# A change to a kernel

A Trainium2 kernel in raw Bass. Each change is traced through the code before it is run; then its result is given, and at the end why.

## The inputs

From the reference program:

~~~python
D_MODEL = 1024
BATCH = 1
SEQ = 256
DEPTH = 2
DEC_BATCH = 8
DEC_SEQ = 8
PAST_LEN = 1024
PAGE_SIZE = 128
HEAD_DIM = 64
N_MIX_HEADS = D_MODEL // HEAD_DIM
POOL_GROUPS = 4
POOL_WINDOWS = (2, 4, 8, 16)
POOL_GRP = HEAD_DIM
POOL_DIM = POOL_GROUPS * POOL_GRP
POOL_PAST = max(POOL_WINDOWS) - 1
ATT_HEADS = (N_MIX_HEADS - POOL_GROUPS) // 2
ATT_DIM = ATT_HEADS * HEAD_DIM
RET_HEADS = N_MIX_HEADS - POOL_GROUPS - ATT_HEADS
RET_DIM = RET_HEADS * HEAD_DIM
MIX_DIM = POOL_DIM + ATT_DIM + RET_DIM
IN_COLS = POOL_DIM + 3 * ATT_DIM + 4 * RET_DIM
MOBA_BLOCK = 256
MOBA_TOPK = 3
Q_BLOCK = 128
RET_CHUNK = 128
D_FF = ((8 * D_MODEL // 3 + 127) // 128) * 128
EPS = 1e-6
kernel_name = "hybrid_pool_moba_retention_step"
_drawn_inputs = setup_inputs
def setup_inputs(seed: int = 0) -> dict:
    key = jax.random.key(seed)
    ks = jax.random.split(key, 20)
    f32 = jnp.float32
    n_pages = PAST_LEN // PAGE_SIZE
    n_pool = (DEC_BATCH * n_pages * 5 + 3) // 4
    def nrm(k, shape, s):
        return jax.random.normal(k, shape, f32) * s
    page_table = jax.random.permutation(ks[6], n_pool)[:DEC_BATCH * n_pages].reshape(DEC_BATCH, n_pages).astype(jnp.int32)
    return {
        "x_prompt": nrm(ks[0], (BATCH, SEQ, D_MODEL), 1.0),
        "x_sample": nrm(ks[1], (DEC_BATCH, DEC_SEQ, D_MODEL), 1.0),
        "cache_k": nrm(ks[2], (DEPTH, n_pool, PAGE_SIZE, ATT_HEADS, HEAD_DIM), 1.0),
        "cache_v": nrm(ks[3], (DEPTH, n_pool, PAGE_SIZE, ATT_HEADS, HEAD_DIM), 1.0),
        "state_pool": nrm(ks[4], (DEPTH, DEC_BATCH, POOL_PAST, POOL_DIM), 1.0),
        "state_ret": nrm(ks[5], (DEPTH, DEC_BATCH, RET_HEADS, HEAD_DIM, HEAD_DIM), 0.1),
        "page_table": page_table,
        "norm_ffn1": 1.0 + nrm(ks[7], (DEPTH, D_MODEL), 0.02),
        "ffn1_w_in": nrm(ks[8], (DEPTH, D_MODEL, 2 * D_FF), D_MODEL ** -0.5),
        "ffn1_w_out": nrm(ks[9], (DEPTH, D_FF, D_MODEL), D_FF ** -0.5),
        "norm_mix": 1.0 + nrm(ks[10], (DEPTH, D_MODEL), 0.02),
        "w_in": nrm(ks[11], (DEPTH, D_MODEL, IN_COLS), D_MODEL ** -0.5),
        "pool_w": nrm(ks[12], (DEPTH, POOL_GROUPS, POOL_GRP, POOL_GRP), POOL_GRP ** -0.5),
        "pool_scale": 1.0 + nrm(ks[13], (DEPTH, POOL_DIM), 0.1),
        "w_out": nrm(ks[14], (DEPTH, MIX_DIM, D_MODEL), MIX_DIM ** -0.5),
        "norm_ffn2": 1.0 + nrm(ks[15], (DEPTH, D_MODEL), 0.02),
        "ffn2_w_in": nrm(ks[16], (DEPTH, D_MODEL, 2 * D_FF), D_MODEL ** -0.5),
        "ffn2_w_out": nrm(ks[17], (DEPTH, D_FF, D_MODEL), D_FF ** -0.5),
        "norm_final": 1.0 + nrm(ks[18], (D_MODEL,), 0.02),
    }
def setup_inputs(seed=0):
    import zlib
    import numpy as np
    out = dict(_drawn_inputs(seed))
    spreads = {}
    factors = {'norm_ffn1': 3.554, 'norm_final': 8.431, 'pool_scale': 4.111, 'norm_ffn2': 8.0}
    for name, (base, spread) in spreads.items():
        noise = np.random.default_rng([zlib.crc32(name.encode()), seed]).standard_normal(out[name].shape)
        drawn = base * np.exp(spread * noise) if base else spread * noise
        out[name] = __import__('jax').numpy.asarray(drawn.astype(out[name].dtype))
    for name, factor in factors.items():
        out[name] = (out[name] * factor).astype(out[name].dtype)
    return out
~~~

## The kernel

This version passes the check below. Parts that the changes do not touch are left out, as marked.

~~~python
from contextlib import ExitStack
import numpy as np
import concourse.bass as bass
from concourse import mybir
F32 = mybir.dt.float32
F32R = mybir.dt.float32r
I32 = mybir.dt.int32
ALU = mybir.AluOpType
ACT = mybir.ActivationFunctionType
AX = mybir.AxisListType.X
P = 128
D = 1024
KT = D // P
DEPTH = 2
SEQ = 256
NB, NT = 8, 8
SMP = NB * NT
TOK = SEQ + SMP
HD = 64
H = 6
HDIM = H * HD
POOL = 256
WINDOWS = (2, 4, 8, 16)
PAST = 15
# ... lines 25 to 28 left out
FF = 2816
# ... lines 30 to 37 left out
ZU, ZQA, ZKA, ZVA, ZQR, ZKR, ZVR, ZG = 0, 2, 5, 8, 11, 14, 17, 20
# ... lines 39 to 42 left out
def constants():
    f = np.float32
    c = {}
    c["ident"] = np.eye(P, dtype=f)
# ... lines 47 to 54 left out
    i = np.arange(SEQ)[None, None, :]
# ... lines 56 to 63 left out
    own = np.full((2 * H * NT, NB // 2, SMP), -BIG)
    for p in range(NB // 2):
# ... lines 66 to 72 left out
    kd[:, 0] = ATT_SCALE * g[None] ** (SEQ - 1 - np.arange(P))[:, None]
# ... lines 74 to 76 left out
    head = 2 * np.arange(3)[None, :] + (np.arange(P) // HD)[:, None]
    c["q_decay"] = (g[head][:, :, None] ** (key_j + 1)[None, None, :]).astype(f)
    c["c_decay"] = (g[head] ** NT).astype(f)
    c["own_b"] = (key_b[:, None] == np.arange(NB)[None, :]).astype(f)
    w = np.array(WINDOWS)[2 * np.arange(2)[None, :] + (np.arange(P) // HD)[:, None]]
    c["inv_cnt"] = (1.0 / np.minimum(w[:, :, None], np.arange(1, SEQ + 1)[None, None, :])).astype(f)
# ... lines 83 to 88 left out
def build(nc, A, C, O):
# ... lines 90 to 94 left out
    with ctx:
        x = sb("x", [P, KT, TOK])
        h_hi = sb("h_hi", [P, KT, TOK], F32R)
        h_lo = sb("h_lo", [P, KT, TOK], F32R)
# ... lines 99 to 101 left out
        rstd = sb("rstd", [P, TOK])
        ssq = sb("ssq", [P, 2, TOK])
        gains = sb("gains", [P, NORMS * KT + 4])
        cst = {n: sb(n, list(C[n].shape)) for n in C}
        ident, head_mean = cst["ident"], cst["head_mean"]
        ones = sb("ones", [P, P])
        eps = sb("eps", [P, 1])
        pages = sb("pages", [1, NB * PAGES], I32)
        wbd = sb("wbd", [P, 2, P])
# ... lines 111 to 115 left out
        tmp = sb("tmp", [P, 2460])
        t_gate = tmp[:, 0:640].rearrange("p (a n) -> p a n", a=2)
        t_up = tmp[:, 640:1280].rearrange("p (a n) -> p a n", a=2)
        t_sil = tmp[:, 1280:1920].rearrange("p (a n) -> p a n", a=2)
# ... lines 120 to 133 left out
        g_hi = at("g_hi", [P, KT, TOK], F32R, zone_at, 0)
        g_lo = at("g_lo", [P, KT, TOK], F32R, zone_at, 10)
        act_hi = at("act_hi", [P, FT, TOK], F32R, arena_at, 0)
        act_lo = at("act_lo", [P, FT, TOK], F32R, arena_at, 27.5)
        z = at("z", [P, ZT, TOK], F32, arena_at, 0)
        vbuf = at("vbuf", [P, 2, PAGES, HDIM], F32, arena_at, 0)
        kr_tok = at("kr_tok", [P, 3, HDIM], F32, arena_at, 28.75)
        vr_tok = at("vr_tok", [P, 3, HDIM], F32, arena_at, 33.25)
        va_tok = at("va_tok", [P, 2, HDIM], F32, arena_at, 37.75)
# ... lines 143 to 146 left out
        pt_p = at("pt_p", [P, 2, 3 * P], F32, arena_at, 54)
# ... lines 148 to 151 left out
        v_bd = [at("v_bd0", [SMP, NB, HD], F32, arena_at, 57), at("v_bd1", [SMP, NB, HD], F32, arena_at, 47.25)]
        att_p = [at("att_p0", [P, 3 * P], F32, arena_at, 59), at("att_p1", [P, 3 * P], F32, zone_at, 17.25)]
        att_s = [at("att_s0", [SMP, SMP], F32, arena_at, 60.5), at("att_s1", [SMP, SMP], F32, zone_at, 18.75)]
        s0 = at("s0", [P, 3, NB, HD], F32, arena_at, 60.75)
        o_sq = at("o_sq", [P, 3, TOK], F32, arena_at, 66.75)
        pre_tok = at("pre_tok", [NB * PAST, POOL], F32, arena_at, 70.5)
        sp_new = at("sp_new", [P, 3, HD], F32, arena_at, 71.5)
        q_dec = at("q_dec", [P, 3, NB, 2, NT], F32, zone_at, 15.75)
        o_past = at("o_past", [P, 3, SMP], F32, zone_at, 19)
# ... lines 161 to 164 left out
        ps = ctx.enter_context(nc.psum_tensor("ps", [P, 8, 512], F32))
# ... lines 166 to 189 left out
        u_out, pre_in = sem("u_out"), sem("pre_in")
        tr_done, tr_act, tr_dve = sem("tr_done"), sem("tr_act"), sem("tr_dve")
        s_done, s_max, s_exp, p_norm = sem("s_done"), sem("s_max"), sem("s_exp"), sem("p_norm")
        pt_done, pt_evac, oa_done, oa_hi = sem("pt_done"), sem("pt_evac"), sem("oa_done"), sem("oa_hi")
        r_done, r_mask, or_done = sem("r_done"), sem("r_mask"), sem("or_done")
# ... lines 195 to 197 left out
        vbd_ok, vbd_used, sp_done = sem("vbd_ok"), sem("vbd_used"), sem("sp_done")
        st_smp, st_prm = sem("st_smp"), sem("st_prm")
        u_ext, pool_d, pool_mm, pool_hi = sem("u_ext"), sem("pool_d"), sem("pool_mm"), sem("pool_hi")
# ... lines 201 to 216 left out
        def y_smp(buf, half, p):
            return buf[HD * half:HD * half + HD, 2:5, bass.ds(p * 16 + SEQ, 16)].rearrange("p f (b q) -> p b f q", b=2)
        def o_smp(half):
            return ps[HD * half:HD * half + HD, 7, 0:192].rearrange("p (b f x) -> p b f x", b=2, f=3)[:, :, :, 8 * half:8 * half + 8]
        def wait_apart(engine, semaphore, value):
            engine.wait_ge(semaphore, value)
            engine.sem_inc(waited, 1)
        block = ctx.enter_context(nc.Block())
        bc2 = lambda ap: ap.unsqueeze(1).to_broadcast([P, 2, TOK])
        @block.sync
        def _(sp_e):
# ... lines 228 to 231 left out
            def ffn_in_first(w, layer, half):
                for slot in range(2):
                    cols = slice(slot * FF, slot * FF + 256)
                    load(w[layer:layer + 1, :, cols].rearrange("a (k p) c -> p (a k) c", p=P), slot, half, 16, 8)
            def ffn_in(w, L, c0, start=0):
                with sp_e.Fori(start, FT // 2) as i:
                    for slot in range(2):
                        cols = bass.ds(i * 256 + slot * FF, 256)
                        load(w[bass.ds(L, 1), :, cols].rearrange("a (k p) c -> p (a k) c", p=P),
# ... lines 241 to 249 left out
            def square(w, L, c0, at_c, slot, cols=256):
                src = w[bass.ds(L, 1), :, at_c].rearrange("a (k p) c -> p (a k) c", p=P)
                load(src, slot, c0, 8 * cols // P, 8)
            sp_e.dma_start(ident[:], C["ident"]).then_inc(x_loaded, 16)
# ... lines 254 to 257 left out
            with sp_e.Fori(0, DEPTH) as L:
# ... lines 259 to 264 left out
                square(A["w_in"], L, half0 + (C_MIX // 2 + 5), slice(2560, 2816), 0)
                square(A["w_in"], L, half0 + (C_MIX // 2 + 5), slice(2816, 2944), 1, cols=P)
                for slot in range(2):
                    square(A["w_out"], L, half0 + C_WO // 2, slice(256 * slot, 256 * slot + 256), slot)
                sp_e.wait_ge(u_out, 2 * L + 2)
                sp_e.dma_start(O["pool_prompt"][bass.ds(L, 1), 0].rearrange("a t c -> (a t) c"),
                               u_tok[P - PAST:P, 0, :]).then_inc(stored_kv, 16)
                sp_e.dma_start(O["pool_sample"][bass.ds(L, 1), :, PAST - NT:PAST, :].rearrange("a b t c -> (a b) t c"),
                               u_tok[0:SMP, 1, :]).then_inc(stored_kv, 16)
                sp_e.dma_start(O["pool_sample"][bass.ds(L, 1), :, 0:PAST - NT, :].rearrange("a b t c -> (a b) t c"),
                               A["state_pool"][bass.ds(L, 1), :, NT:PAST, :].rearrange("a b t c -> (a b) t c")
                               ).then_inc(stored_kv, 16)
                sp_e.wait_ge(tr_act, 9 * L + 9)
                for name, src, own in (("k", ka_tok, ka_tok[0:SMP, 2, :]), ("v", va_tok, v_own[:, :])):
# ... lines 279 to 282 left out
                def load_v(p, first):
                    for bb in range(2):
                        if not first:
                            wait_apart(sp_e, pv_done, L * NB + p * 2 + (bb - 1))
# ... lines 287 to 292 left out
                sp_e.wait_ge(pool_d, L + 1)
# ... lines 294 to 299 left out
                sp_e.wait_ge(st_smp, 3 * L + 3)
# ... lines 301 to 306 left out
                for slot in range(2):
                    square(A["w_out"], L, half0 + (C_WO // 2 + 1), slice(512 + 256 * slot, 768 + 256 * slot), slot)
# ... lines 309 to 322 left out
        def _(pool):
            pool.dma_start(pages[:], A["page_table"].rearrange("b n -> (b n)").unsqueeze(0)).then_inc(loaded, 16)
            pool.memset(wbd[:], 0.0).then_inc(prep, 1)
# ... lines 326 to 345 left out
            for n in C:
                if n != "ident":
                    pool.dma_start(cst[n][:], C[n]).then_inc(loaded, 16)
            with pool.Fori(0, DEPTH) as L:
                add_squares(L * 12 + 4)
                pool.wait_ge(chunk_used, L * C_ALL + (C_MIX + 2))
                for t in range(2):
                    for a in range(2):
                        o = HD * a
                        pool.dma_start(wbd[o:o + HD, t, o:o + HD], A["pool_w"][L, 2 * t + a]).then_inc(aux_loaded, 16)
# ... lines 356 to 359 left out
                pool.dma_start(pre_tok[:], A["state_pool"][L].rearrange("b t c -> (b t) c")).then_inc(aux_loaded, 16)
# ... lines 361 to 364 left out
                es = ext[:, 542:910].rearrange("p (t b n) -> p t b n", t=2, b=NB)
                sums = [(tmp[:, a:a + 542].rearrange("p (t n) -> p t n", t=2),
                         tmp[:, a + 542:a + 910].rearrange("p (t b n) -> p t b n", t=2, b=NB)) for a in (0, 910)]
                dm = tmp[:, 1820:2460].rearrange("p (t n) -> p t n", t=2)
                wait_apart(pool, evac_done, L * G_ALL + (GROUPS0 + G_MIX + 12))
                pool.memset(ep[:, :, 0:PAST], 0.0)
                pool.tensor_copy(ep[:, :, PAST:], z[:, ZU:ZU + 2, 0:SEQ])
                for t in range(2):
                    pool.tensor_copy(es[:, t, :, PAST:], z[:, ZU + t, SEQ:].rearrange("p (b n) -> p b n", b=NB)).then_inc(u_ext, 1)
                wait_apart(pool, pre_in, L + 1)
                src_p, src_s = ep, es
                for n, w in enumerate(WINDOWS):
# ... lines 377 to 379 left out
                    pool.tensor_tensor(dst_p[:, :, w - 1:], src_p[:, :, w - 1:], src_p[:, :, w - 1 - s:PAST + SEQ - s], ALU.add)
                    for t in range(2):
                        pool.tensor_tensor(dst_s[:, t, :, w - 1:], src_s[:, t, :, w - 1:],
                                           src_s[:, t, :, w - 1 - s:PAST + NT - s], ALU.add)
                    pool.drain()
                    o, t = HD * (n % 2), n // 2
                    d_p, d_s = dm[o:o + HD, t, 0:SEQ], dm[o:o + HD, t, SEQ:]
                    pool.tensor_tensor(d_p, dst_p[o:o + HD, t, PAST:], cst["inv_cnt"][o:o + HD, t, :], ALU.mult)
                    d_s3 = d_s.rearrange("p (b n) -> p b n", b=NB)
                    pool.tensor_scalar(d_s3, dst_s[o:o + HD, t, :, PAST:], 1.0 / w, None, ALU.mult)
                    pool.drain()
                    pool.tensor_tensor(d_p, d_p, z[o:o + HD, ZU + t, 0:SEQ], ALU.subtract)
                    ins = pool.tensor_tensor(d_s, d_s, z[o:o + HD, ZU + t, SEQ:], ALU.subtract)
                    src_p, src_s = dst_p, dst_s
                ins.then_inc(pool_d, 1)
                pool.wait_ge(tr_act, 9 * L + 9)
                for h in range(H):
                    if h >= 2:
                        pool.wait_ge(vbd_used, H * L + (h - 1))
                    pool.tensor_tensor(v_bd[h % 2][:], vr_tok[0:SMP, 2, h * HD:h * HD + HD].unsqueeze(1).to_broadcast([SMP, NB, HD]),
                                       cst["own_b"][:].unsqueeze(2).to_broadcast([SMP, NB, HD]), ALU.mult).then_inc(vbd_ok, 1)
# ... lines 401 to 406 left out
        def _(act):
# ... lines 408 to 430 left out
            def root(n):
                act.wait_ge(stat_done, n)
                act.activation(rstd[:], ps[:, 4, 0:TOK], ACT.Sqrt, scale=1.0 / D, bias=eps[:, 0:1]).then_inc(std_done, 1)
# ... lines 434 to 459 left out
            with act.Fori(0, DEPTH) as L:
# ... lines 461 to 470 left out
                def tokens(t):
                    n = P if t < 2 else SMP
                    for kind, bank, dst in ((0, 4, ka_tok[0:n, t, :]),
                                            (1, 5, va_tok[:, t, :] if t < 2 else v_own[:, :]),
                                            (3, 7, vr_tok[0:n, t, :])):
# ... lines 476 to 484 left out
                act.activation(k_own_hi[:], z[:, ZKA:ZKA + 3, SEQ:], ACT.Copy).then_inc(kown_hi_s, 1)
                tokens(2)
                def exp(h):
                    s = h % 2
                    act.wait_ge(s_max, H * L + (h + 1))
# ... lines 490 to 493 left out
                def att_hi(f):
                    act.wait_ge(oa_done, 3 * L + (f + 1))
                    act.activation(h_hi[:, 2 + f, 0:SEQ], ps[:, 4, 0:SEQ], ACT.Copy).then_inc(oa_hi, 1)
                exp(0)
                for h in range(H):
# ... lines 499 to 502 left out
                    act.activation(pt_p[:, s, :], ps[:, 2 + s, 0:384], ACT.Copy).then_inc(pt_evac, 1)
                    if h == 0:
                        hi_split(half0 + C_WO // 2, 1)
                    if s:
                        act.wait_ge(o_gated, 3 * L + (f + 1))
                        act.activation(o_sq[:, f, :], ps[:, 7, 0:TOK], ACT.Square).then_inc(o_sqd, 1)
# ... lines 509 to 512 left out
                for t in range(2):
                    act.wait_ge(pool_mm, 2 * L + (t + 1))
                    act.activation(h_hi[:, t, :], ps[:, (5, 0)[t], 0:TOK], ACT.Copy, scale=gains[:, bass.ds(L * 2 + (NORMS * KT + t), 1)]).then_inc(pool_hi, 1)
                att_hi(2)
                def root_o(f):
                    act.wait_ge(mean_done, 3 * L + (f + 1))
                    act.activation(o_sq[:, f, :], ps[:, (2, 3, 7)[f], 0:TOK], ACT.Sqrt, bias=eps[:, 0:1]).then_inc(o_std, 1)
# ... lines 520 to 547 left out
                def out_evac(p, bb):
                    act.wait_ge(pv_done, L * NB + p * 2 + (bb + 1))
# ... lines 550 to 591 left out
                act.activation(ident_r[:], ident[:], ACT.Copy).then_inc(ident_ok, 1)
# ... lines 593 to 611 left out
        def _(dve):
# ... lines 613 to 626 left out
            def ffn_in(L, c0, g0, f):
                with dve.Fori(0, FT // 2) as i:
# ... lines 629 to 631 left out
                    dve.tensor_tensor(t_gate, ps[:, 0:2, 0:TOK], bc2(rstd[:]), ALU.mult).then_inc(evac_done, 1)
# ... lines 633 to 635 left out
                    dve.tensor_tensor(t_up, ps[:, 2:4, 0:TOK], bc2(rstd[:]), ALU.mult).then_inc(evac_done, 1)
# ... lines 637 to 643 left out
            def add_to_x(L, g, chunks, scale):
                dve.wait_ge(chunk_used, L * C_ALL + (chunks + 2))
                b = 2 * (g % 2)
                dve.scalar_tensor_tensor(out=x[:, 2 * g:2 * g + 2, :], in0=ps[:, b:b + 2, 0:TOK], scalar=scale,
# ... lines 648 to 658 left out
                            gx_pair(h_hi, h_lo, norm, g)
                        if g == 3 and n == 2:
                            lo_split(L * (C_ALL // 2) + (c0 + c) // 2, c % 2)
            dve.memset(ones[:], 1.0).then_inc(prep, 1)
            dve.memset(eps[:], EPS).then_inc(prep, 1)
            dve.memset(ss[:], 0.0).then_inc(prep, 1)
            dve.sem_inc(split_done, 2)
            dve.sem_inc(kt_ok, 3)
            for j in range(4):
                dve.wait_ge(x_tr, j + 1)
                dve.tensor_copy(x[:, 2 * j:2 * j + 2, :], ps[:, 2 * j:2 * j + 2, 0:TOK]).then_inc(evac_done, 1)
                if j == 0:
                    dve.wait_ge(gain_tr, 1)
                    n = 3 * DEPTH * KT
                    dve.tensor_copy(gains[:, 0:n].rearrange("p (l n k) -> p n l k", l=DEPTH, n=3),
                                    ps[:, 0, TOK:TOK + n].rearrange("p (n l k) -> p n l k", l=DEPTH, n=3))
                    dve.tensor_copy(gains[:, n:], ps[:, 0, TOK + n:TOK + NORMS * KT + 4]).then_inc(gain_ok, 1)
                dve.drain()
                if j == 1:
                    lo_split(0, 0)
                if j:
                    gx_pair(h_hi, h_lo, 0, j - 1)
            gx_pair(h_hi, h_lo, 0, 3)
            lo_split(0, 1)
            with dve.Fori(0, DEPTH) as L:
                half0 = L * (C_ALL // 2)
                norm = L * 3
                invert(norm + 1)
                ffn_in(L, C_F1I, G_F1I, L * 2)
                ffn_out(L, C_F1O, norm + 1)
                invert(norm + 2)
                with dve.Fori(0, 5) as i:
                    for slot in range(2):
                        dve.wait_ge(chunk_used, L * C_ALL + i * 2 + (C_MIX + slot + 3))
                        dve.tensor_tensor(z[:, bass.ds(i * 4 + 2 * slot, 2), :], ps[:, 2 * slot:2 * slot + 2, 0:TOK],
                                          bc2(rstd[:]), ALU.mult).then_inc(evac_done, 1)
                        lo_split(half0 + i + (C_MIX // 2 + 1), slot)
                dve.wait_ge(loaded, 16 * len(C))
                def k_tokens(t):
                    n = P if t < 2 else SMP
                    dve.wait_ge(tr_done, 12 * L + (4 * t + 3))
                    dve.tensor_tensor(kr_tok[0:n, t, :].rearrange("p (h d) -> p h d", h=H),
                                      ps[0:n, 6, 0:HDIM].rearrange("p (h d) -> p h d", h=H),
                                      cst["k_decay"][0:n, t, :].unsqueeze(2).to_broadcast([n, H, HD]), ALU.mult).then_inc(tr_dve, 1)
                dve.memset(q_dec[:], 0.0)
                dve.drain()
                for a in range(2):
                    o = HD * a
                    for f in range(3):
                        ins = dve.tensor_tensor(q_dec[o:o + HD, f, :, 1 - a, :],
                                                z[o:o + HD, ZQR + f, SEQ:].rearrange("p (b t) -> p b t", b=NB),
                                                cst["q_decay"][o:o + HD, f, :].rearrange("p (b t) -> p b t", b=NB), ALU.mult)
                ins.then_inc(q_dec_ok, 1)
                dve.wait_ge(chunk_used, L * C_ALL + (C_MIX + 13))
                dve.tensor_tensor(z[:, 20:22, :], ps[:, 0:2, 0:TOK], bc2(rstd[:]), ALU.mult).then_inc(evac_done, 1)
                dve.wait_ge(past_done, L + 1)
                for a in range(2):
                    o = HD * a
                    ins = dve.tensor_copy(o_past[o:o + HD, :, :].rearrange("p f (b t) -> p f b t", b=NB),
                                          ps[o:o + HD, 2, 0:384].rearrange("p (f b a t) -> p f b a t", f=3, b=NB, a=2)[:, :, :, 1 - a, :])
                ins.then_inc(past_ok, 1)
                lo_split(half0 + (C_WO // 2), 0)
                k_tokens(0)
                dve.wait_ge(chunk_used, L * C_ALL + (C_MIX + 14))
                dve.tensor_tensor(z[:, 22, :], ps[:, 2, 0:TOK], rstd[:], ALU.mult).then_inc(evac_done, 1)
                dve.drain()
                es = ext[:, 542:910].rearrange("p (t b n) -> p t b n", t=2, b=NB)
# ... lines 726 to 732 stand in the diff
                dve.tensor_tensor(k_own_lo[:], z[:, ZKA:ZKA + 3, SEQ:], k_own_hi[:].bitcast(F32), ALU.subtract).then_inc(kown_ok, 1)
                k_tokens(2)
                def smax(h):
                    s = h % 2
                    dve.wait_ge(s_done, H * L + (h + 1))
                    if h >= 2:
                        dve.wait_ge(pt_done, H * L + (h - 1))
                    dve.scalar_tensor_tensor(out=s_p[:, s, :], in0=cst["dist_p"][:], scalar=-SLOPES[h] / ATT_SCALE,
                                             in1=ps[:, s, 0:384], op0=ALU.mult, op1=ALU.add)
                    dve.drain()
                    dve.tensor_reduce(st[:, 8:9], s_p[:, s, 0:256], AX, ALU.max)
                    dve.tensor_reduce(st[:, 9:10], s_p[:, s, 256:384], AX, ALU.max)
                    dve.drain()
                    dve.tensor_scalar(st[:, 2 * s:2 * s + 2], st[:, 8:10], -ATT_SCALE, None, ALU.mult).then_inc(s_max, 1)
                def decay_mask(h):
                    dve.wait_ge(r_done, H * L + (h + 1))
                    p, s = att_p[h % 2], att_s[h % 2]
                    dve.tensor_tensor(p[:, 0:256], ps[:, 5, 0:256], cst["decay_p"][:, h, :], ALU.mult)
                    dve.tensor_tensor(p[:, 256:384], ps[:, 5, 256:384], cst["decay_p"][:, h, 0:P], ALU.mult)
                    dve.tensor_tensor(s[:], ps[0:SMP, 5, 384:448], cst["decay_s"][:, h, :], ALU.mult).then_inc(r_mask, 1)
                def normalise(h):
                    s = h % 2
                    dve.wait_ge(s_exp, H * L + (h + 1))
                    dve.reciprocal(st[:, 12:14], st[:, 4 + 2 * s:6 + 2 * s])
                    dve.drain()
                    dve.tensor_scalar(s_p[:, s, 0:256], s_p[:, s, 0:256], st[:, 12:13], None, ALU.mult)
                    dve.tensor_scalar(s_p[:, s, 256:384], s_p[:, s, 256:384], st[:, 13:14], None, ALU.mult).then_inc(p_norm, 1)
                def gate(f):
                    dve.wait_ge(or_done, 3 * L + (f + 1))
                    dve.tensor_tensor(z[:, ZG + f, :], ps[:, 7, 0:TOK], z[:, ZG + f, :], ALU.mult).then_inc(o_gated, 1)
                def att_lo(f):
                    dve.wait_ge(oa_hi, 3 * L + (f + 1))
                    dve.tensor_tensor(h_lo[:, 2 + f, 0:SEQ], ps[:, 4, 0:SEQ], h_hi[:, 2 + f, 0:SEQ].bitcast(F32),
                                      ALU.subtract).then_inc(y_ready, 1)
                def new_state(f):
                    dve.wait_ge(vbd_used, H * L + (2 * f + 2))
                    dve.scalar_tensor_tensor(out=s0[:, f, :, :].rearrange("p b v -> p (b v)"),
                                             in0=s0[:, f, :, :].rearrange("p b v -> p (b v)"), scalar=cst["c_decay"][:, f:f + 1],
                                             in1=ps[:, 6, :], op0=ALU.mult, op1=ALU.add).then_inc(st_smp, 1)
                smax(0)
                decay_mask(0)
                for h in range(H):
                    f = h // 2
                    normalise(h)
                    if h + 1 < H:
                        dve.drain()
                        smax(h + 1)
                        decay_mask(h + 1)
                    if h == 1:
                        lo_split(half0 + (C_WO // 2), 1)
                    if h == 0:
                        dve.wait_ge(g_silu, L + 1)
                    if h % 2:
                        gate(f)
                        if f:
                            new_state(f - 1)
                    elif f:
                        att_lo(f - 1)
                for t in range(2):
                    dve.wait_ge(pool_hi, 2 * L + (t + 1))
                    dve.scalar_tensor_tensor(out=h_lo[:, t, :], in0=ps[:, (5, 0)[t], 0:TOK],
                                             scalar=gains[:, bass.ds(L * 2 + (NORMS * KT + t), 1)],
                                             in1=h_hi[:, t, :].bitcast(F32), op0=ALU.mult, op1=ALU.subtract).then_inc(y_ready, 1)
                att_lo(2)
                new_state(2)
                def or_norm(f):
                    dve.wait_ge(o_std, 3 * L + (f + 1))
# ... lines 800 to 822 left out
                def soft_in(p):
                    R = slice(0, 96)
# ... lines 825 to 914 left out
        def _(pe):
            def products(slot, nk, cols, k0, k_all, hi, lo, bank, ready=None):
                for a in range(cols):
                    for kk in range(nk):
# ... lines 919 to 921 left out
                        w = slice((kk * cols + a) * P, (kk * cols + a + 1) * P)
                        out = ps[:, bank + a, 0:TOK]
# ... lines 924 to 931 left out
            def sum_squares(n):
                pe.wait_ge(ssq_done, n * 4)
                pe.matmul(ps[:, 4, 0:TOK], ones[:], ssq[:, 0, :], start=True, stop=False)
                pe.matmul(ps[:, 4, 0:TOK], ones[:], ssq[:, 1, :], start=False, stop=True).then_inc(stat_done, 1)
            def square_group(L, half, g, slot, hi, lo, ready, cols=2):
                chunk_split(half, slot)
                banks_free(L, g)
                products(slot, KT, cols, 0, KT, hi, lo, 2 * slot, ready)
# ... lines 940 to 948 left out
                        square_group(L, half + i, i * 2 + (g0 + slot), slot, hi, lo, None)
            def ffn_out(L, c0, g0, f):
                with pe.Fori(0, 2) as i:
                    for g in range(2):
                        for n, (a, b) in enumerate(OUT_K):
                            c = 3 * g + n
                            chunk_split(L * (C_ALL // 2) + i * 3 + (c0 + c) // 2, c % 2)
                            pe.wait_ge(act_ready, f * (FT // 2) + (b + 1) // 2)
                            if n == 0:
                                banks_free(L, i * 2 + (g0 + g))
                            products(c % 2, b - a, 2, a, FT, act_hi, act_lo, 2 * g)
            for s, n in ((chunk_used, 2), (sc_done, 2), (pt2_done, 1)):
                pe.sem_inc(s, n)
            pe.wait_ge(x_loaded, 16 * 4)
            for j in range(4):
                for a in range(2):
                    k = 2 * j + a
                    for t in range(3):
                        n = P if t < 2 else SMP
                        ins = pe.transpose(ps[:, k, t * P:t * P + n], x_tok[0:n, t, k * P:k * P + P], ident[0:n, 0:n])
                ins.then_inc(x_tr, 1)
                if j == 1:
                    pe.wait_ge(gain_loaded, 16 * GAIN_LOADS)
                    pe.wait_ge(evac_done, 1)
                    pe.transpose(ps[:, 0, TOK:TOK + NORMS * KT + 4], g_rows[:], ident[0:NORMS * KT + 4, 0:NORMS * KT + 4]).then_inc(gain_tr, 1)
            pe.wait_ge(prep, 6)
            with pe.Fori(0, DEPTH) as L:
                half0 = L * (C_ALL // 2)
                norm = L * 3
                ffn_in(L, C_F1I, G_F1I, norm, h_hi, h_lo)
                ffn_out(L, C_F1O, G_F1O, L * 2)
                square_group(L, half0 + C_MIX // 2, G_MIX, 0, h_hi, h_lo, gx(norm + 1))
                sum_squares(norm + 2)
                square_group(L, half0 + C_MIX // 2, G_MIX + 1, 1, h_hi, h_lo, None)
                with pe.Fori(1, 5) as i:
                    for slot in range(2):
                        square_group(L, half0 + i + C_MIX // 2, i * 2 + (G_MIX + slot), slot, h_hi, h_lo, None)
                square_group(L, half0 + (C_MIX // 2 + 5), G_MIX + 10, 0, h_hi, h_lo, None)
                def tokens(t):
                    n = P if t < 2 else SMP
                    if t:
                        wait_apart(pe, tr_act, 9 * L + 3 * t)
                        wait_apart(pe, tr_dve, 3 * L + t)
                    for kind, zt in enumerate((ZKA, ZVA, ZKR, ZVR)):
                        for f in range(3):
                            ins = pe.transpose(ps[0:n, 4 + kind, P * f:P * f + P], z[:, zt + f, P * t:P * t + n], ident[:])
                        ins.then_inc(tr_done, 1)
                pe.wait_ge(evac_done, L * G_ALL + (GROUPS0 + G_MIX + 10))
                pe.wait_ge(aux_loaded, L * (16 * AUX_LOADS) + 16 * AUX_LOADS)
                pe.wait_ge(q_dec_ok, L + 1)
                for f in range(3):
                    q = q_dec[:, f, :, :, :].rearrange("p b a t -> p (b a t)")
                    pe.matmul(ps[HD:P, 2, P * f:P * f + NT], s0[:, f, 0, :], q[:, 0:NT], start=True, stop=True)
                    for b in range(NB - 1):
                        c = 2 * NT * b + NT
                        pe.matmul(ps[:, 2, P * f + c:P * f + c + 2 * NT], s0[:, f, b:b + 2, :].rearrange("p b v -> p (b v)"),
                                  q[:, c:c + 2 * NT], start=True, stop=True)
                    ins = pe.matmul(ps[0:HD, 2, P * f + P - NT:P * f + P], s0[:, f, NB - 1, :], q[:, P - NT:P], start=True, stop=True)
                ins.then_inc(past_done, 1)
                for t in range(2):
                    pe.transpose(ps[:, 3, P * t:P * t + P], z[:, ZU + t, P:2 * P], ident[:])
                for t in range(2):
                    ins = pe.transpose(ps[0:SMP, 3, POOL + P * t:POOL + P * t + P], z[:, ZU + t, SEQ:], ident[:])
                ins.then_inc(u_tr, 1)
                tokens(0)
                pe.wait_ge(past_ok, L + 1)
                square_group(L, half0 + (C_MIX // 2 + 5), G_MIX + 11, 1, h_hi, h_lo, None, cols=1)
# ... lines 1016 to 1056 stand in the diff
                    if h >= 2:
                        pe.wait_ge(pt_evac, H * L + (h - 1))
# ... lines 1059 to 1109 stand in the diff
                        pe.wait_ge(kt_ok, L * 48 + p * 12 + (3 * i + f + 1))
                        for j in range(4):
                            ins = pe.transpose(ps[:, 4 + f, P * j:P * j + P], kbuf[:, i % 2, j, P * f:P * f + P], ident[:])
                        ins.then_inc(kt_tr, 1)
                def key_scores(p, i):
                    bb, c = i // 2, i % 2
                    pe.wait_ge(kt_ok, L * 48 + p * 12 + (3 * i + 6))
                    for f in range(3):
                        q = slice(144 * f + 48 * bb, 144 * f + 48 * bb + 96)
                        out = ps[0:96, c, :]
                        pe.matmul(out, q_hi[:, q], kt_hi[:, i % 2, f, :], start=(bb == 0 and f == 0), stop=False)
                        pe.matmul(out, q_hi[:, q], kt_lo[:, i % 2, f, :], start=False, stop=False)
                        ins = pe.matmul(out, q_lo[:, q], kt_hi[:, i % 2, f, :], start=False, stop=(bb == 1 and f == 2))
                    ins.then_inc(sc_done, 1)
                def own_scores():
                    for bb in range(2):
                        for f in range(3):
                            q = slice(144 * f + 48 * bb, 144 * f + 48 * bb + 96)
                            out = ps[0:96, 2, 0:SMP]
                            pe.matmul(out, q_hi[:, q], k_own_hi[:, f, :], start=(bb == 0 and f == 0), stop=False)
                            pe.matmul(out, q_hi[:, q], k_own_lo[:, f, :], start=False, stop=False)
                            ins = pe.matmul(out, q_lo[:, q], k_own_hi[:, f, :], start=False, stop=(bb == 1 and f == 2))
                    ins.then_inc(own_done, 1)
                def transpose_probs(p):
                    pe.wait_ge(sm_ok, L * 4 + p + 1)
                    for j in range(5):
                        ins = pe.transpose(ps[:, 3, 96 * j:96 * j + 96], sp[:, P * j:P * j + P], ident[0:96, 0:96])
                    ins.then_inc(pt2_done, 1)
                    for j in range(5, 8):
                        pe.transpose(ps[:, 2, 96 * (j - 5):96 * (j - 4)], sp[:, P * j:P * j + P], ident[0:96, 0:96])
                    pe.transpose(ps[0:SMP, 2, 288:384], sp[:, PAST_LEN:], ident[0:96, 0:96]).then_inc(pt2_done, 1)
                def smp_out(p, bb, first):
                    if bb == 0:
                        pe.wait_ge(pt2_evac, L * 8 + p * 2 + 2)
                        if not first:
                            pe.wait_ge(y_ready, 12 * L + p + 8)
                    pe.wait_ge(v_landed[bb], L * 512 + p * 128 + 128)
                    for j in range(PAGES + 1):
                        for f in range(3):
                            rows = P if j < PAGES else SMP
                            c = 96 * j + 48 * bb + 16 * f
                            v = vbuf[:, bb, j, P * f:P * f + P] if j < PAGES else v_own[:, P * f:P * f + P]
                            ins = pe.matmul(ps[32 * f:32 * f + 32, (7, 3)[bb], 0:P], pt_s[0:rows, c:c + 32], v,
                                            start=(j == 0), stop=(j == PAGES))
                    ins.then_inc(pv_done, 1)
                def transpose_out(p):
                    for bb in range(2):
                        wait_apart(pe, o_evac, L * NB + p * 2 + (bb + 1))
                        ins = pe.transpose(ps[:, 7, 96 * bb:96 * bb + 96], o_tok[:, bb, :], ident[0:96, 0:96])
                    ins.then_inc(ot_done, 1)
                def body(p, n):
                    transpose_k(p, 0)
                    if n >= 2:
                        smp_out(p - 2, 1, False)
                    transpose_k(p, 1)
                    if n == 0:
                        mean_squares()
                    pe.wait_ge(qp_ok, L * 4 + p + 1)
                    if n >= 1:
                        pe.wait_ge(sm_in, L * 4 + p)
                    key_scores(p, 0)
                    if n >= 2:
                        transpose_out(p - 2)
                    if n == 0:
                        key_scores(p, 1)
                    transpose_k(p, 2)
                    if n:
# ... lines 1177 to 1187 left out
                def mean_squares():
                    pe.wait_ge(o_sqd, 3 * L + 3)
                    pe.wait_ge(pt_evac, H * L + H)
                    pe.wait_ge(st_prm, L + 1)
                    for f in range(3):
                        pe.matmul(ps[:, (2, 3, 7)[f], 0:TOK], head_mean[:], o_sq[:, f, :], start=True, stop=True).then_inc(mean_done, 1)
                pe.wait_ge(st_smp, 3 * L + 3)
# ... lines 1195 to 1200 left out
                def out_part(slot, ks, first):
                    for a in range(2):
                        for k in ks:
                            w = slice((k * 2 + a) * P, (k * 2 + a + 1) * P)
                            out = ps[:, 2 * slot + a, 0:TOK]
# ... lines 1206 to 1251 left out
_OUTS = [("y_prompt", (1, SEQ, D)), ("y_sample", (NB, NT, D)),
         ("k_prompt", (DEPTH, 1, SEQ, H, HD)), ("v_prompt", (DEPTH, 1, SEQ, H, HD)),
         ("pool_prompt", (DEPTH, 1, PAST, POOL)), ("ret_prompt", (DEPTH, 1, H, HD, HD)),
         ("k_sample", (DEPTH, NB, NT, H, HD)), ("v_sample", (DEPTH, NB, NT, H, HD)),
         ("pool_sample", (DEPTH, NB, PAST, POOL)), ("ret_sample", (DEPTH, NB, H, HD, HD))]
def kernel(**inputs):
# ... lines 1258 to 1272 left out
    return tuple(r.results[0]["out_" + name] for name, _ in _OUTS)
~~~

## The check

Each version is built for the chip and then run in the instruction-level simulator with its race detector on. The run must end, and the outputs must be finite and agree with the reference within bounds. A version can fail by a data race, a semaphore race, a deadlock, NaN or inf, wrong values, a read of memory that it has not written, or a refusal by the build. The simulator fills memory that was never written with NaN and refuses most reads of bytes that still belong to an earlier tile.

## Change 1, to the kernel above

~~~diff
--- before.py
+++ after.py
@@ -726,7 +726,7 @@
                 k_tokens(1)
                 dve.wait_ge(pre_tr, L + 1)
                 for t in range(2):
-                    ins = dve.tensor_copy(es[:, t, :, 0:PAST], ps[:, 1, 120 * t:120 * t + 120].rearrange("p (b n) -> p b n", b=NB))
+                    ins = dve.tensor_copy(es[:, t, :, 0:PAST], ps[:, 2, 120 * t:120 * t + 120].rearrange("p (b n) -> p b n", b=NB))
                 ins.then_inc(pre_in, 1)
                 dve.tensor_copy(q_smp[:], z[:, ZQA:ZQA + 3, SEQ:])
                 dve.wait_ge(kown_hi_s, L + 1)
@@ -1016,41 +1016,48 @@
                 tokens(1)
                 pe.wait_ge(evac_done, L * G_ALL + (GROUPS0 + G_MIX + 12))
                 for t in range(2):
-                    ins = pe.transpose(ps[:, 1, 120 * t:120 * t + 120], pre_tok[:, P * t:P * t + P], ident[0:120, 0:120])
+                    ins = pe.transpose(ps[:, 2, 120 * t:120 * t + 120], pre_tok[:, P * t:P * t + P], ident[0:120, 0:120])
                 ins.then_inc(pre_tr, 1)
                 tokens(2)
-                def scores(h):
-                    f, o, s = h // 2, HD * (h % 2), h % 2
-                    if h >= 2:
-                        wait_apart(pe, s_max, H * L + (h - 1))
-                    q, k = z[o:o + HD, ZQA + f, :], z[o:o + HD, ZKA + f, :]
-                    pe.matmul(ps[:, s, 0:256], q[:, P:2 * P], k[:, 0:SEQ], start=True, stop=True)
-                    pe.matmul(ps[:, s, 256:384], q[:, 0:P], k[:, 0:P], start=True, stop=True).then_inc(s_done, 1)
+                def head(h):
+                    return h // 2, slice(HD * (h % 2), HD * (h % 2) + HD), slice(h * HD, h * HD + HD)
+                def scores(f):
+                    if f:
+                        wait_apart(pe, s_max, H * L + 2 * f)
+                    for part, q, k in ((slice(0, 256), slice(P, 2 * P), slice(0, SEQ)), (slice(256, 384), slice(0, P), slice(0, P))):
+                        for h in (2 * f, 2 * f + 1):
+                            r = head(h)[1]
+                            ins = pe.matmul(ps[:, h % 2, part], z[r, ZQA + f, q], z[r, ZKA + f, k], start=True, stop=True)
+                            if part.start:
+                                ins.then_inc(s_done, 1)
                 def ret_scores(h):
-                    f, o = h // 2, HD * (h % 2)
+                    f, r, c = head(h)
                     if h:
                         wait_apart(pe, r_mask, H * L + h)
-                    q, k = z[o:o + HD, ZQR + f, :], z[o:o + HD, ZKR + f, :]
+                    q, k = z[r, ZQR + f, :], z[r, ZKR + f, :]
                     pe.matmul(ps[:, 5, 0:256], k[:, 0:P], q[:, 0:SEQ], start=True, stop=True)
                     pe.matmul(ps[:, 5, 256:384], k[:, P:2 * P], q[:, P:2 * P], start=True, stop=True)
                     pe.matmul(ps[0:SMP, 5, 384:448], k[:, SEQ:], q[:, SEQ:], start=True, stop=True).then_inc(r_done, 1)
-                def ret_out(h):
-                    f, o, c = h // 2, HD * (h % 2), slice(h * HD, h * HD + HD)
-                    pe.wait_ge(r_mask, H * L + (h + 1))
-                    if h % 2 == 0 and f:
+                def ret_out(f):
+                    pe.wait_ge(r_mask, H * L + (2 * f + 2))
+                    if f:
                         pe.wait_ge(o_sqd, 3 * L + f)
+                    heads = [(h % 2,) + head(h)[1:] for h in (2 * f, 2 * f + 1)]
                     for t in range(2):
-                        ins = pe.matmul(ps[o:o + HD, 7, TOK + HD * f:TOK + HD * f + HD], kr_tok[:, t, c], vr_tok[:, t, c],
-                                        start=(t == 0), stop=(t == 1))
-                    if h == H - 1:
+                        for s, r, c in heads:
+                            ins = pe.matmul(ps[r, 7, TOK + HD * f:TOK + HD * f + HD], kr_tok[:, t, c], vr_tok[:, t, c],
+                                            start=(t == 0), stop=(t == 1))
+                    if f == 2:
                         ins.then_inc(sp_done, 1)
-                    probs = att_p[h % 2]
-                    pe.matmul(ps[o:o + HD, 7, 0:256], vr_tok[:, 0, c], probs[:, 0:256], start=True, stop=False)
-                    pe.matmul(ps[o:o + HD, 7, 128:256], vr_tok[:, 1, c], probs[:, 256:384], start=False, stop=True)
-                    pe.matmul(ps[o:o + HD, 7, 256:320], ident[:, o:o + HD], o_past[:, f, :], start=True, stop=False)
-                    ins = pe.matmul(ps[o:o + HD, 7, 256:320], vr_tok[0:SMP, 2, c], att_s[h % 2][:], start=False, stop=True)
-                    if h % 2:
-                        ins.then_inc(or_done, 1)
+                    for s, r, c in heads:
+                        pe.matmul(ps[r, 7, 0:256], vr_tok[:, 0, c], att_p[s][:, 0:256], start=True, stop=False)
+                    for s, r, c in heads:
+                        pe.matmul(ps[r, 7, 128:256], vr_tok[:, 1, c], att_p[s][:, 256:384], start=False, stop=True)
+                    for s, r, c in heads:
+                        pe.matmul(ps[r, 7, 256:320], ident[:, r], o_past[:, f, :], start=True, stop=False)
+                    for s, r, c in heads:
+                        ins = pe.matmul(ps[r, 7, 256:320], vr_tok[0:SMP, 2, c], att_s[s][:], start=False, stop=True)
+                    ins.then_inc(or_done, 1)
                 def transpose_p(h):
                     s = h % 2
                     pe.wait_ge(p_norm, H * L + (h + 1))
@@ -1059,51 +1066,50 @@
                     for n, c in enumerate((256, 0, 128)):
                         ins = pe.transpose(ps[:, 2 + s, P * n:P * n + P], s_p[:, s, c:c + P], ident[:])
                     ins.then_inc(pt_done, 1)
-                def att_out(h):
-                    f, o, s, c = h // 2, HD * (h % 2), h % 2, slice(h * HD, h * HD + HD)
-                    pe.wait_ge(pt_evac, H * L + (h + 1))
-                    if s == 0 and f:
+                def att_out(f):
+                    pe.wait_ge(pt_evac, H * L + (2 * f + 2))
+                    if f:
                         pe.wait_ge(y_ready, 12 * L + f)
-                    pe.matmul(ps[o:o + HD, 4, 0:256], va_tok[:, 0, c], pt_p[:, s, 0:256], start=True, stop=False)
-                    ins = pe.matmul(ps[o:o + HD, 4, 128:256], va_tok[:, 1, c], pt_p[:, s, 256:384], start=False, stop=True)
-                    if s:
-                        ins.then_inc(oa_done, 1)
+                    for t, cols, p_cols in ((0, slice(0, 256), slice(0, 256)), (1, slice(128, 256), slice(256, 384))):
+                        for h in (2 * f, 2 * f + 1):
+                            _, r, c = head(h)
+                            ins = pe.matmul(ps[r, 4, cols], va_tok[:, t, c], pt_p[:, h % 2, p_cols], start=(t == 0), stop=(t == 1))
+                    ins.then_inc(oa_done, 1)
+                def smp_state(f):
+                    wait_apart(pe, vbd_ok, H * L + (2 * f + 2))
+                    if f:
+                        wait_apart(pe, st_smp, 3 * L + f)
+                    for h in (2 * f, 2 * f + 1):
+                        _, r, c = head(h)
+                        pe.matmul(ps[r, 6, :], kr_tok[0:SMP, 2, c], v_bd[h % 2][:].rearrange("p b v -> p (b v)"),
+                                  start=True, stop=True).then_inc(vbd_used, 1)
                 scores(0)
                 pe.wait_ge(tr_act, 9 * L + 9)
                 pe.wait_ge(tr_dve, 3 * L + 3)
                 pe.wait_ge(u_out, 2 * L + 2)
                 pe.wait_ge(pre_in, L + 1)
                 ret_scores(0)
-                def smp_state(h):
-                    f, o, c = h // 2, HD * (h % 2), slice(h * HD, h * HD + HD)
-                    wait_apart(pe, vbd_ok, H * L + (h + 1))
-                    if h % 2 == 0 and f:
-                        wait_apart(pe, st_smp, 3 * L + f)
-                    pe.matmul(ps[o:o + HD, 6, :], kr_tok[0:SMP, 2, c], v_bd[h % 2][:].rearrange("p b v -> p (b v)"),
-                              start=True, stop=True).then_inc(vbd_used, 1)
-                for h in range(H):
-                    if h + 1 < H:
-                        scores(h + 1)
-                        ret_scores(h + 1)
-                    ret_out(h)
-                    if h < H - 1:
-                        transpose_p(h)
-                    if h > 1:
-                        smp_state(h - 2)
-                    if h:
-                        att_out(h - 1)
-                    if h == H - 1:
-                        transpose_p(h)
-                    if h == H - 1:
-                        pe.wait_ge(pool_d, L + 1)
-                        pe.wait_ge(s_max, H * L + (H - 1))
-                        pe.wait_ge(r_mask, H * L + H)
-                        for t in range(2):
-                            pe.matmul(ps[:, (5, 0)[t], 0:TOK], wbd[:, t, :], tmp[:, 1820 + TOK * t:1820 + TOK * t + TOK],
-                                      start=True, stop=True).then_inc(pool_mm, 1)
-                smp_state(H - 2)
-                smp_state(H - 1)
-                att_out(H - 1)
+                for f in range(3):
+                    ret_scores(2 * f + 1)
+                    if f:
+                        att_out(f - 1)
+                    transpose_p(2 * f)
+                    if f < 2:
+                        scores(f + 1)
+                    ret_out(f)
+                    if f < 2:
+                        ret_scores(2 * f + 2)
+                    if f:
+                        smp_state(f - 1)
+                    transpose_p(2 * f + 1)
+                pe.wait_ge(pool_d, L + 1)
+                pe.wait_ge(s_max, H * L + (H - 1))
+                pe.wait_ge(r_mask, H * L + H)
+                for t in range(2):
+                    pe.matmul(ps[:, (5, 0)[t], 0:TOK], wbd[:, t, :], tmp[:, 1820 + TOK * t:1820 + TOK * t + TOK],
+                              start=True, stop=True).then_inc(pool_mm, 1)
+                smp_state(2)
+                att_out(2)
                 def transpose_k(p, i):
                     pe.wait_ge(k_landed[i % 2], L * 512 + p * 128 + 64 * (i // 2 + 1))
                     for f in range(3):
~~~

### Trace

1. Hunks in order.
 - DVE's `es` copy reads `ps[:, 2, ...]` instead of bank 1, under `pre_tr` and `pre_in`.
 - PE's `pre_tok` transposes write bank 2 instead of bank 1.
 - `head(h)` is new. `scores(f)` does two heads into banks 0 and 1 (`s_max`, `s_done`). `ret_scores(h)` is only re-spelled (bank 5). `ret_out(f)` interleaves two heads in bank 7 (`r_mask`, `o_sqd`, `sp_done`, `or_done`).
 - `att_out(f)` interleaves two heads in bank 4 (`pt_evac`, `y_ready`, `oa_done`). `smp_state(f)` does two heads in bank 6 (`vbd_ok`, `st_smp`, `vbd_used`).
 - The six-trip loop becomes three trips, and the pool matmuls move behind it.

2. Is bank 2 free for the `pre_tok` transposes? Its users just before are the past products, read into `o_past`, and the single-column group read by `dve.tensor_tensor(z[:, 22, :], ps[:, 2, 0:TOK], ...)`. PE waits for `evac_done` at `G_MIX + 12`, the increment on that read, and the `o_past` copies come earlier on DVE, the last one raising `past_ok`. Columns 0:240 fit the bank. The next writer is `transpose_p(0)`, and PE passes `pe.wait_ge(pre_in, L + 1)` before it, so the DVE read has ended.

3. `scores(0)` now writes bank 1 before the `pre_in` wait. With the old bank this would overwrite `pre_tok`; with bank 2 it does not. Banks 0 and 1 last held the group evacuated into `z[:, 20:22, :]`, whose `evac_done` increment precedes the one for `z[:, 22]`. They are free.

4. `scores(f)`, f=0: the order is head 0 cols 0:256 bank 0, head 1 cols 0:256 bank 1, head 0 cols 256:384, head 1 cols 256:384. `part.start` is 0 then 256, so `s_done` goes to 1 on head 0's second product and 2 on head 1's. Heads use rows 0:64 and 64:128, hence different row tiles that may run together. The Trainium skill's PSUM page forbids different row tiles in one bank at once; here each head has its own bank, and parity keeps one row tile per bank. DVE's `smax(0)` may read bank 0 while PE writes bank 1, which is a different bank.
 At f=1 PE waits for `s_max` 2, at f=2 for 4: both earlier heads' PSUM reads precede those increments, with `dve.drain()` between.

5. Can interleaving clear accumulation bits? In `ret_out`, head 2f writes partitions 0:64 and head 2f+1 writes 64:128. The PSUM page gives the zero region as one bank times the written quadrants, so each `start=True` touches only its own head's two quadrants. Within a head the order is state t=0, t=1; probs 0:256 then 128:256; `ident` 256:320 then `att_s`. Each group closes before the next start. `att_out` follows the same pattern in bank 4: 0:256 starts for both heads, then 128:256 adds for both. The sums are unchanged.

6. Are `att_p` and `att_s` overwritten too early? `decay_mask(2)` writes slot 0 after `r_done` 3, which comes from `ret_scores(2)`, issued after `ret_out(0)`; matmuls complete in program order by the TensorE page. `decay_mask(3)` needs `r_done` 4, later still. At f=1, `ret_scores(3)` precedes `ret_out(1)`, which waits for `r_mask` 4, and `ret_scores(4)` follows it. Both slots hold heads 2 and 3 at the read. At f=2 `ret_out(2)` waits for `r_mask` 6, and no `decay_mask` of this layer rewrites them afterwards.

7. `pt_p` holds heads 0 and 1 until `att_out(0)`. That call waits for `pt_evac` 2 and stands before `transpose_p(2)`. ACT's overwrite of slot 0 is of head 2's transposes, so it follows `pt_done` 3, though its wait is in left-out lines. `att_out(1)` likewise precedes `transpose_p(4)`. Bank 4 reuse: `y_ready` 12L+1 is `att_lo(0)`, which itself follows `oa_hi`, so both readers are done. At f=2 the target 12L+2 is `att_lo(1)`, ahead of the pool increments on DVE.

8. Bank 7: `ret_out(1)` waits for `o_sqd` 1, whose ACT read follows `o_gated` 1, the DVE read. `or_done` rises once per pair, matching `3 * L + (f + 1)`. `sp_done` rises once, on head 5's t=1 product, which follows head 4's. Its consumer is left out, but the same bank-7 products followed that increment before.

9. Deadlock, first trip. PE: `ret_scores(1)` needs `r_mask` 1, given by `decay_mask(0)`. `transpose_p(0)` needs `p_norm` 1, from `normalise(0)`, which needs `exp(0)`. DVE then does `smax(1)` (`s_done` 2 already due) and `decay_mask(1)` (`r_done` 2 due). So `scores(1)` sees `s_max` 2 and `ret_out(0)` sees `r_mask` 2. `ret_scores(2)` follows. DVE at h=1 does `normalise(1)`, `smax(2)` with `s_done` 3 and `pt_done` 1, `decay_mask(2)` with `r_done` 3, `gate(0)` with `or_done` 1. `transpose_p(1)` needs only `p_norm` 2. No cycle.

10. Middle trip. `ret_scores(3)` needs `r_mask` 3, given at DVE h=1. `att_out(0)` needs `pt_evac` 2. `transpose_p(2)` needs `p_norm` 3, at the start of DVE h=2. DVE's `smax(3)` needs `s_done` 4 and `pt_done` 2, both issued in trip 0, and gives `s_max` 4 for `scores(2)`. `att_lo(0)` needs `oa_hi` 1, and `att_out(0)` has gone. `ret_out(1)` needs `o_sqd` 1. `smp_state(0)` needs `vbd_ok` 2, which Pool gives without waiting for `vbd_used`. `transpose_p(3)` needs `p_norm` 4. DVE h=3 then finds `r_done` 5, `or_done` 2 and `vbd_used` 2.

11. Last trip and tail. `ret_scores(5)` needs `r_mask` 5 (DVE h=3); `att_out(1)` needs `pt_evac` 4 and `y_ready` 12L+1 (DVE h=2). `smax(5)` needs `pt_done` 4, issued in trip 1. `smp_state(1)` needs `vbd_ok` 4 and `st_smp` 1; Pool's heads 2 and 3 wait for `vbd_used` 1 and 2, both from `smp_state(0)`. `new_state(1)` finds `vbd_used` 4. `smp_state(2)` needs `vbd_ok` 6 and `st_smp` 2; `att_out(2)` needs `pt_evac` 6 and `y_ready` 12L+2. Every giver stands earlier.

12. Pool matmuls write banks 5 and 0 after `r_mask` 6 and `s_max` 5. Head 4 is bank 0's last score, so its reader is done; head 5's is in bank 1. Bank 6 is rewritten only after `st_smp`, and its two heads share row tile 0 with separate column tiles. `v_bd` rewrites wait for `vbd_used` per head, and each matmul still increments it.

13. Operands: `z[r, ...]` starts at 0 or 64 for both inputs, `ident[:, r]` is 128 by 64, and `heads` unpacks as slot, rows, columns. All new names are defined before use, and no SBUF buffer grows.

14. Weighing: no fault was found. The riskiest new access is `scores(0)` in bank 1 before `pre_in`, closed by `ps[:, 2, 120 * t:120 * t + 120]`; the next is the pair of row tiles, closed by bank `h % 2`. The left-out ACT lines leave a small doubt. The forecast is a pass.

Verdict before the run: it passes the check (chance of passing: 90 in 100).

### Result

The version passed the check.

## Why change 1 passed

A near version failed with a data race:

~~~text
PsumBankConflict: PSUM bank conflict (core 0): PE WRITE(ps) and the earlier DVE READ(ps) both use PSUM bank 1, partitions 0-31, and nothing orders them: the earlier instruction is DVE instruction #147 and engine PE is only synchronized with DVE instructions through #145.
Prior Instruction I-3343 : DVE TensorCopy out=[dt.float32@ext_66_set+726:[[912, 128], [23, 8], [1, 15]]] in=[dt.float32@ps_set+632:[[4096, 128], [1, 120]]]  update:S[pre_in]++1
[cut]
~~~

From that version to this one:

~~~diff
--- before.py
+++ after.py
@@ -727,5 +727,5 @@
                 dve.wait_ge(pre_tr, L + 1)
                 for t in range(2):
-                    ins = dve.tensor_copy(es[:, t, :, 0:PAST], ps[:, 1, 120 * t:120 * t + 120].rearrange("p (b n) -> p b n", b=NB))
+                    ins = dve.tensor_copy(es[:, t, :, 0:PAST], ps[:, 2, 120 * t:120 * t + 120].rearrange("p (b n) -> p b n", b=NB))
                 ins.then_inc(pre_in, 1)
                 dve.tensor_copy(q_smp[:], z[:, ZQA:ZQA + 3, SEQ:])
@@ -1017,5 +1017,5 @@
                 pe.wait_ge(evac_done, L * G_ALL + (GROUPS0 + G_MIX + 12))
                 for t in range(2):
-                    ins = pe.transpose(ps[:, 1, 120 * t:120 * t + 120], pre_tok[:, P * t:P * t + P], ident[0:120, 0:120])
+                    ins = pe.transpose(ps[:, 2, 120 * t:120 * t + 120], pre_tok[:, P * t:P * t + P], ident[0:120, 0:120])
                 ins.then_inc(pre_tr, 1)
                 tokens(2)
~~~

The place that could most easily break is bank 1. In the new `scores(f)`, `scores(0)` issues head 1's product into `ps[:, 1, ...]`, and PE issues it before `pe.wait_ge(pre_in, L + 1)`. In the near version the `pre_tok` transposes also used bank 1, and DVE copied them out with `ps[:, 1, 120 * t:120 * t + 120]`, the last copy carrying `pre_in`.

The message names that pair: a PE write of bank 1 against DVE TensorCopy I-3343, which updates `pre_in`, with PE synchronized only through DVE #145 while the copy is #147. The particular PE instruction is not printed; likely it is head 1's first product in `scores(0)`.

The two edited lines move the transposes and their reads to bank 2. Bank 2's earlier readers, the `o_past` copies and the `z[:, 22, :]` evacuation, are covered by `past_ok` and by the `evac_done` wait before the transposes. Its next writer in the printed order, `transpose_p(0)`, comes after the `pre_in` wait. The deciding rule is the PSUM page's: two engines must not touch one bank and quadrant at once, so their accesses must be ordered by bank and quadrant, not by address. The message applies it.

The trace in hindsight. The forecast was right. Step 3 decided it: it saw that `scores(0)` writes bank 1 before the `pre_in` wait and that bank 2 removes the clash; step 2 showed bank 2 free on both sides. Step 3 spoke of an overwrite; the message reports a bank conflict, the same missing order.

Step 10's "Pool gives without waiting for `vbd_used`" is true for `vbd_ok` 2, the count it speaks of, since the guard is `if h >= 2`. Step 8 is false in "the same bank-7 products followed that increment before": in the old `ret_out(h)` head 4's output products came before the `sp_done` increment and only head 5's followed it, while in `ret_out(2)` both heads' products follow it.

Step 7 rested on left-out ACT lines for the `pt_p` overwrite, step 8 on the left-out consumer of `sp_done`. The pass settles both for the checker; the chip was not run.

To carry over. When a matmul group is widened to a second PSUM bank, list that bank's last readers on other engines and find the wait ahead of the first new write; if the wait comes later in the queue, the earlier data can go to another bank, or the wait can move ahead of that write.
